# A change to a kernel

A Trainium2 kernel in raw Bass. Each change is traced through the code before it is run; then its result is given, and at the end why.

## The inputs

From the reference program:

~~~python
D_MODEL = 1024
BATCH = 1
SEQ = 512
DEPTH = 1
N_META = 16
SB_BLOCK = 128
PAD = SB_BLOCK - N_META
SB_HEADS = 8
SB_HEAD_DIM = 64
SB_WIDTH = SB_HEADS * SB_HEAD_DIM
DN_HEADS = 8
DN_HEAD_DIM = 64
DN_WIDTH = DN_HEADS * DN_HEAD_DIM
DN_CONV = 4
DN_CHUNK = 64
PEER_HEADS = 8
PEER_N_KEYS = 128
PEER_N_EXPERTS = PEER_N_KEYS * PEER_N_KEYS
PEER_QUERY_DIM = 256
PEER_HALF = PEER_QUERY_DIM // 2
PEER_TOPK = 16
PEER_TOKEN_BLOCK = 256
EPS = 1e-6
IN_SPLITS = [SB_WIDTH, SB_WIDTH, SB_WIDTH, 3 * DN_WIDTH, DN_WIDTH, DN_HEADS, DN_HEADS, D_MODEL, D_MODEL]
IN_COLS = sum(IN_SPLITS)
kernel_name = "hybrid_stickbreak_gdn_peer_block"
_drawn_inputs = setup_inputs
def setup_inputs(seed: int = 0) -> dict:
    key = jax.random.key(seed)
    ks = jax.random.split(key, 20)
    f32 = jnp.float32
    def nrm(k, shape, s):
        return jax.random.normal(k, shape, f32) * s
    dt = jnp.exp(jax.random.uniform(ks[8], (DEPTH, DN_HEADS), f32, np.log(1e-3), np.log(1e-1)))
    return {
        "x": nrm(ks[0], (BATCH, SEQ, D_MODEL), 1.0),
        "meta_tokens": nrm(ks[1], (N_META, D_MODEL), 1.0),
        "norm1_g": 1.0 + nrm(ks[2], (DEPTH, D_MODEL), 0.02),
        "w_in": nrm(ks[3], (DEPTH, D_MODEL, IN_COLS), D_MODEL ** -0.5),
        "sb_q_norm_g": 1.0 + nrm(ks[4], (DEPTH, SB_HEAD_DIM), 0.02),
        "sb_k_norm_g": 1.0 + nrm(ks[5], (DEPTH, SB_HEAD_DIM), 0.02),
        "dn_conv_w": nrm(ks[6], (DEPTH, DN_CONV, 3 * DN_WIDTH), DN_CONV ** -0.5),
        "dn_a_log": jnp.log(jax.random.uniform(ks[7], (DEPTH, DN_HEADS), f32, 1.0, 16.0)),
        "dn_dt_bias": dt + jnp.log(-jnp.expm1(-dt)),
        "dn_out_norm_g": 1.0 + nrm(ks[9], (DEPTH, DN_HEAD_DIM), 0.02),
        "w_sb_out": nrm(ks[10], (DEPTH, SB_WIDTH, D_MODEL), SB_WIDTH ** -0.5),
        "w_dn_out": nrm(ks[11], (DEPTH, DN_WIDTH, D_MODEL), DN_WIDTH ** -0.5),
        "w_o": nrm(ks[12], (DEPTH, D_MODEL, D_MODEL), D_MODEL ** -0.5),
        "norm2_g": 1.0 + nrm(ks[13], (DEPTH, D_MODEL), 0.02),
        "peer_w_q": nrm(ks[14], (DEPTH, D_MODEL, PEER_HEADS * PEER_QUERY_DIM), D_MODEL ** -0.5),
        "peer_sub_keys": nrm(ks[15], (DEPTH, 2, PEER_N_KEYS, PEER_HALF), PEER_HALF ** -0.5),
        "peer_u": nrm(ks[16], (DEPTH, PEER_N_EXPERTS, D_MODEL), D_MODEL ** -0.5),
        "peer_v": nrm(ks[17], (DEPTH, PEER_N_EXPERTS, D_MODEL), 0.5),
    }
def setup_inputs(seed=0):
    import zlib
    import numpy as np
    out = dict(_drawn_inputs(seed))
    spreads = {}
    factors = {'sb_q_norm_g': 4.344, 'sb_k_norm_g': 4.16, 'dn_out_norm_g': 2.833}
    for name, (base, spread) in spreads.items():
        noise = np.random.default_rng([zlib.crc32(name.encode()), seed]).standard_normal(out[name].shape)
        drawn = base * np.exp(spread * noise) if base else spread * noise
        out[name] = __import__('jax').numpy.asarray(drawn.astype(out[name].dtype))
    for name, factor in factors.items():
        out[name] = (out[name] * factor).astype(out[name].dtype)
    return out
~~~

## The kernel

This version passes the check below. Parts that the changes do not touch are left out, as marked.

~~~python
import itertools
import math
from contextlib import ExitStack
import concourse.bass as bass
from concourse import mybir
ALU = mybir.AluOpType
ACT = mybir.ActivationFunctionType
F32 = mybir.dt.float32
F32R = mybir.dt.float32r
F16 = mybir.dt.float16
U32 = mybir.dt.uint32
AX_X = mybir.AxisListType.X
P = 128
D = 1024
DC = D // P
META = 16
SEQ = 512
TOK = META + SEQ
NT = SEQ // P
HEADS = 8
HD = 64
PAIRS = HEADS // 2
EPS = 1e-6
KEYS = 128
TOPK = 16
HK = HEADS * TOPK
# ... lines 27 to 34 left out
class Turn:
    def __init__(self, eng, sem):
        self.eng, self.sem, self.base, self.count = eng, sem, 0, 0
    def __call__(self, instruction):
        self.count += 1
        instruction.then_inc(self.sem, 1)
    def wait(self):
        self.eng.wait_ge(self.sem, self.base + self.count)
# ... lines 43 to 45 left out
def products(nc, out, stationary, moving, first, last):
    (sh, sl), (mh, ml) = stationary, moving
    nc.tensor.matmul(out, sh, mh, start=first, stop=False)
    nc.tensor.matmul(out, sh, ml, start=False, stop=False)
    return nc.tensor.matmul(out, sl, mh, start=False, stop=last)
def constants(nc, ctx, c):
# ... lines 52 to 58 stand in the diff
    c["gains"] = sb(ctx, "gains", [P, DC])
    c["small"] = sb(ctx, "small", [P, 28])
    c["conv_w"] = sb(ctx, "conv_w", [P, 3, PAIRS, 4])
FRONT_RING = 3
MID = TOK // 2
# ... lines 64 to 78 left out
CHUNKS = chunk_list()
# ... lines 80 to 95 left out
A_OFF = {4: 0, 3: 128, 2: 384, 1: 768, 0: 1280}
# ... lines 97 to 99 left out
class Plan:
    def __init__(self):
# ... lines 102 to 106 left out
        self.steps, self.split, self.take = {}, {}, {}
# ... lines 108 to 110 left out
        for at, (i, name, count) in enumerate(order):
            if name == "end":
                count = 8 * len(CHUNKS)
            while count and j < quota[i]:
# ... lines 115 to 119 left out
                k, count = k + n, count - n
# ... lines 121 to 132 left out
def front(nc, c, ap, gates_dram, mixed_dram):
    with ExitStack() as own:
        sb = lambda name, shape, dt=F32: c["sb"](own, name, shape, dt)
        sem = lambda name: own.enter_context(nc.semaphore(name))
        def in_place(name, low_name, shape):
            with ExitStack() as raw:
                whole = c["sb"](raw, name, shape)
            return whole, sb(low_name, shape, F32R)
        c["levels"] = sb("levels", [P, LEVELS, P])
        xh = sb("xh", [P, DC, TOK], F32R)
        x, xl = in_place("x", "xl", [P, DC, TOK])
        ring_h = sb("ring_h", [P, FRONT_RING, DC, P], F32R)
        ring, ring_l = in_place("ring", "ring_l", [P, FRONT_RING, DC, P])
# ... lines 146 to 184 left out
        ml = sb("level_mt", [P, 2, NT + 1, 2, P])
# ... lines 186 to 202 left out
        S = {name: sem(name) for name in names}
# ... lines 204 to 376 left out
        def _(act):
# ... lines 378 to 424 left out
            for i in range(PAIRS):
# ... lines 426 to 488 left out
                for u, (unit, a) in enumerate(UNITS):
# ... lines 490 to 497 left out
                    elif unit == "z":
                        e, kb = ATT[a]
                        r, q0 = tile_rows(kb), first_query(kb)
                        part = az[0:r, a % 2, q0:]
# ... lines 502 to 535 left out
        def _(dve):
            turn = Turn(dve, dve_steps)
# ... lines 538 to 565 left out
            def convolve(i, ws):
                done = {}
# ... lines 568 to 584 left out
            for k in range(DC):
                dve.wait_ge(S["x_hi"], k + 1)
                dve.wait_ge(S["squared"], k + 1)
                inc(nc.vector.scalar_tensor_tensor(out=xl[:, k, :], in0=x[:, k, :], scalar=c["gains"][:, k:k + 1],
                                                   in1=xh[:, k, :].bitcast(F32), op0=ALU.mult, op1=ALU.subtract), "x_lo")
                dve.wait_ge(S["v_hi"], k + 1)
# ... lines 591 to 597 stand in the diff
            dve.wait_ge(S["norm_roots"], 1)
            for t, n in enumerate((1, 2, 3, 4, 0)):
# ... lines 600 to 735 left out
                    inc(nc.vector.tensor_tensor(xx[0:r, n, :, 1, 0:r], both(c["ident"][0:r, 0:r], 2),
                                                ml[0:r, 0, n, :, 0:r], ALU.subtract), "xt_ready")
# ... lines 738 to 795 left out
        def _(pe):
# ... lines 797 to 856 left out
            for i in range(PAIRS):
# ... lines 858 to 895 left out
                    nc.tensor.transpose(bank[:, 4, (n - 1) * P:n * P], kq[:, n, 0, :], c["ident"][:, :])
                    nc.tensor.transpose(bank[:, 2, (n - 1) * P:n * P], act_[:, 2, lo:hi], c["ident"][:, :])
                nc.tensor.transpose(bank[0:META, 5, 0:P], kq[:, 0, 0, 0:META], c["ident"][:, :])
                inc(nc.tensor.transpose(bank[0:META, 5, P:2 * P], act_[:, 2, 0:META], c["ident"][:, :]), "transposed")
# ... lines 900 to 920 left out
                for u, (unit, a) in enumerate(UNITS):
# ... lines 922 to 950 left out
                    elif unit == "z":
# ... lines 952 to 958 left out
                        inc(mm(bank[0:r, a % 2, q0:], kn[half(e), lo:hi], qn[half(e), q0:], start=True, stop=False,
                               skip_group_check=True), "z_scores")
# ... lines 961 to 1003 left out
                for n in range(NT + 1):
                    r = tile_rows(n)
                    if n:
# ... lines 1007 to 1010 left out
                        inc(mm(bank[:, v_bank(n), 0:P], wt[:, n, :], state[:, n, :], start=False, stop=True,
                               skip_group_check=True), "v_new_ready")
                        mm(bank[:, 1, (n - 1) * P:n * P], state[:, n, :], qd[:, n, :], start=True, stop=False,
                           skip_group_check=True)
# ... lines 1015 to 1030 left out
                            inc(last, "o_ready")
                    fill("chain", n, 1)
# ... lines 1033 to 1049 stand in the diff
    N = KEYS
    u_rows, v_dram = ap["peer_u_rows"], ap["peer_v"]
    with ExitStack() as own:
# ... lines 1053 to 1060 stand in the diff
            with ExitStack() as raw_rows:
                mixer_out = c["sb"](raw_rows, "mixer_out", [P, DC, SEQ])
            ol, oh = (c["sb"](one, name, [P, DC, SEQ], F32R) for name in ("ol", "oh"))
            mh_, ml_ = (c["sb"](one, name, [P, DC, SEQ], F32R) for name in ("mixed_hi", "mixed_lo"))
        shared = sb("shared", [P, 2 * HALF_ROWS])
        with ExitStack() as two:
            gates = c["sb"](two, "gates", [P, 2, 2, SEQ])
            parts = c["sb"](two, "gated_parts", [P, 2, 2, SEQ])
            x = c["sb"](two, "x_rows", [P, 2, SEQ])
            sq, sq_sum = c["sb"](two, "h_squares", [P, 2, SEQ]), c["sb"](two, "h_square_sum", [P, SEQ])
# ... lines 1071 to 1087 stand in the diff
            nonlocal at
            size = math.prod(shape)
# ... lines 1090 to 1098 left out
        top = carve([HEADS, TOPK])
        rankf = carve([2, HEADS, TOPK])
# ... lines 1101 to 1116 stand in the diff
        gate_loaded = [sem(f"gate_loaded{k}") for k in range(2)]
        x_loaded = [sem(f"x_again{k}") for k in range(2)]
# ... lines 1119 to 1126 stand in the diff
        def _(sp):
            def load(s):
                r = s % R
                place = raw[:, r, :].rearrange("p (c i) -> p c i", i=P)
                if s >= V:
                    source, place = v_dram[s - V], raw[:, r, :]
                elif s >= U:
                    source = ap["peer_u"][s - U]
                elif s >= QUERY:
                    source = ap["w_q"][s - QUERY]
                else:
                    source = ap["w_mixers"][s] if s < OUT else ap["w_o"][s - OUT]
                sp.dma_start(place, source).then_inc(loaded[r], 16)
            def load_next(s):
                sp.wait_ge(S["lo_done"], s + 1)
                load(s + R)
            def store_acts(j):
# ... lines 1144 to 1152 stand in the diff
                    sp.wait_ge(S["w_lo_done"], j - R + 1)
                sp.wait_ge(acts_stored[r], 16 * (j // R + 1))
                sp.dma_start(acts_in[:, r, :], acts_dram[j]).then_inc(w_loaded[r], 16)
                sp.dma_start(gates_in[:, r, :], gates_dram[j]).then_inc(w_loaded[r], 16)
            load(0)
            for k in range(DC):
                sp.dma_start(mixer_out[:, k, :], mixed[k]).then_inc(mixed_loaded[k], 16)
                if k % 4 == 3:
                    load(k // 4 + 1)
            load(3)
# ... lines 1163 to 1169 stand in the diff
                if j == N:
                    for b in range(2):
                        sp.wait_ge(rows_stored[b], 16 * STORES[b])
                    for w in range(R):
# ... lines 1174 to 1181 stand in the diff
                load_w(j + R)
            for m in range(DC):
                sp.wait_ge(S["y_added"], m + 1)
                sp.dma_start(out[m], h[:, m, :]).then_inc(S["out_stored"], 16)
            sp.wait_ge(S["out_stored"], 16 * DC)
        @block.scalar
        def _(act):
            def hi(s):
                act.wait_ge(loaded[s % R], 16 * (s // R + 1))
                if s >= R:
                    act.wait_ge(S["chunk_used"], s - R + 1)
                nc.scalar.activation(wh[:, s % R, :], raw[:, s % R, :], ACT.Copy).then_inc(S["hi_done"], 1)
            def mixed_row(k):
                act.wait_ge(mixed_loaded[k], 16)
                nc.scalar.activation(oh[:, k, :], mixer_out[:, k, :], ACT.Copy).then_inc(S["mixed_hi"], 1)
            def mix_row(m):
                act.wait_ge(S["mix_ready"], m + 1)
                nc.scalar.activation(mh_[:, m, :], parts[:, m % 2, 0, :], ACT.Copy).then_inc(S["mix_hi"], 1)
            def square(m):
# ... lines 1201 to 1203 left out
                nc.scalar.activation(sq[:, m % 2, :] if m else sq_sum[:, :], h[:, m, :],
                                     ACT.Square).then_inc(S["h_squared"], 1)
# ... lines 1206 to 1212 stand in the diff
                                     ACT.Copy).then_inc(S["score_stored"], 1)
            def gelu(j):
                act.wait_ge(S["chunk_used"], U + j + 1)
                if j >= R:
                    act.wait_ge(acts_stored[j % R], 16 * (j // R))
                nc.scalar.activation(acts[:, j % R, :], ps[:, 6 + j % 2, 0:MANY], ACT.Gelu).then_inc(S["gelu_done"], 1)
            def exponents(i):
# ... lines 1220 to 1226 stand in the diff
                        act.wait_ge(rows_stored[b % 2], 16 * (b // 2))
                    t0 = n * GATE_TOKENS + g * 4
                    nc.scalar.activation(rows[b % 2][:, :, t0:t0 + 4].rearrange("p j t -> p t j"),
                                         ps[:, 4 + g, :].rearrange("p (t j) -> p t j", j=KEYS), ACT.Copy,
# ... lines 1231 to 1236 stand in the diff
            hi(0)
            for k in range(DC):
# ... lines 1239 to 1254 left out
            nc.scalar.activation(rstd[:, :], ps[:, 0, :], ACT.Ln, bias=c["eps"][:, :],
                                 scale=1.0 / D).then_inc(S["root_log"], 1)
# ... lines 1257 to 1259 left out
            for q in range(2 * HEADS):
                hi(QUERY + q + 3)
                if q >= 2:
                    store_scores(q - 2)
                if q < DC:
# ... lines 1265 to 1272 stand in the diff
                if s >= 3:
                    hi(U + s)
                if s < PAIRS_A and s % ROUTE_CHUNKS == ROUTE_CHUNKS - 3:
# ... lines 1276 to 1278 left out
                if s >= 3:
                    gelu(s - 3)
                    if 0 <= s - 3 - PAIRS_A < PAIRS_B:
                        move(s - 3 - PAIRS_A)
            for j in range(N):
                if j + 3 < N:
# ... lines 1285 to 1304 stand in the diff
                for g in range(2):
                    pool.dma_start(gates[:, m % 2, g, :], mix_gates[m + g * DC]).then_inc(gate_loaded[m % 2], 16)
            for m in range(DC):
                if m >= 2:
# ... lines 1309 to 1330 stand in the diff
            def low(s):
                dve.wait_ge(S["hi_done"], s + 1)
                v.tensor_tensor(wl[:, s % R, :], raw[:, s % R, :], wh[:, s % R, :].bitcast(F32),
                                ALU.subtract).then_inc(S["lo_done"], 1)
            def mixed_row(k):
                dve.wait_ge(S["mixed_hi"], k + 1)
                v.tensor_tensor(ol[:, k, :], mixer_out[:, k, :], oh[:, k, :].bitcast(F32),
                                ALU.subtract).then_inc(S["mixed_lo"], 1)
# ... lines 1339 to 1351 left out
            def residual(m):
# ... lines 1353 to 1359 left out
                v.scalar_tensor_tensor(out=ol[:, m, :], in0=h[:, m, :], scalar=gain2(m), in1=oh[:, m, :].bitcast(F32),
                                       op0=ALU.mult, op1=ALU.subtract).then_inc(S["hg_lo"], 1)
            def sum_squares(m):
# ... lines 1363 to 1365 left out
                v.tensor_tensor(sq_sum[:, :], sq_sum[:, :], sq[:, m % 2, :], ALU.add).then_inc(S["h_summed"], 1)
            def norm_row(k):
# ... lines 1368 to 1370 left out
                v.scalar_tensor_tensor(out=normed[:, k % 2, :], in0=h[:, k, :], scalar=gain2(k), in1=rstd[:, :],
# ... lines 1372 to 1378 stand in the diff
                if q >= 2:
                    dve.wait_ge(S["scored"], q - 1)
                v.tensor_tensor(query[:, q % 2, :], ps[:, 2 + q % 2, :], rstd[:, :], ALU.mult).then_inc(S["query_ready"], 1)
            ahead = itertools.chain([None] * 3, range(3, N))
            def low_next():
                j = next(ahead)
                if j is not None:
                    low(U + j)
            count = 0
# ... lines 1388 to 1392 left out
            def best(values, found, index, lo8, middle, end):
# ... lines 1394 to 1400 left out
                if lo8 == 0:
                    end()
                    for x, o in zip(values, found):
                        last = v.match_replace(x, o[:, 0:8], x, -3.0e38)
                    step(last)
# ... lines 1406 to 1415 stand in the diff
                halves = [(hh, k) for hh in range(HEADS) for k in range(2)]
                s = scores[:, i, :, :]
                low_next()
# ... lines 1419 to 1424 left out
                grid = [P, HEADS, TOPK, TOPK]
# ... lines 1426 to 1453 left out
                for k in range(2):
                    v.tensor_reduce(picked[:, k, :].rearrange("p (h k) -> p h k", k=TOPK), square(match[:, k, :, :]),
                                    AX_X, ALU.add)
                low_next()
# ... lines 1458 to 1509 stand in the diff
                if k == 3:
# ... lines 1511 to 1532 left out
            low_next()
# ... lines 1534 to 1539 stand in the diff
            low(V)
# ... lines 1541 to 1545 left out
            for j in range(N):
                if j + 2 < N:
# ... lines 1548 to 1561 stand in the diff
                dve.wait_ge(S["y_done"], m + 1)
                v.tensor_tensor(h[:, m, :], h[:, m, :], ps[:, m, :], ALU.add).then_inc(S["y_added"], 1)
        @block.tensor
        def _(pe):
            def split_weights(s):
                return lambda k: tuple(part[:, s % R, k * P:(k + 1) * P] for part in (wh, wl))
            def mix(m):
                w = split_weights(MIX + m)
                pe.wait_ge(S["lo_done"], MIX + m + 1)
# ... lines 1571 to 1588 left out
            def project_query(q):
# ... lines 1590 to 1604 left out
                last.then_inc(S["chunk_used"], 1)
            def score(q):
# ... lines 1607 to 1609 left out
                for t in range(NT):
                    last = nc.tensor.matmul(ps[:, 4 + q % 2, t * P:(t + 1) * P], query[:, q % 2, t * P:(t + 1) * P],
                                            keys[:, q % 2, :], start=True, stop=True)
# ... lines 1613 to 1633 stand in the diff
                for k in range(3):
                    last = nc.tensor.transpose(ps[:, k, i * P:(i + 1) * P], picked[:, k, :], c["ident"][:, :])
# ... lines 1636 to 1651 stand in the diff
                pe.wait_ge(S["w_lo_done"], j + 1)
                for m in range(DC):
                    if j == 0 and m == 4:
                        pe.wait_ge(S["gates_moved"], 2 * PAIRS_B)
                    if j == 0 and m == 6:
                        pe.wait_ge(S["gelu_done"], N)
                    cols = slice(m * P, (m + 1) * P)
                    last = products(nc, ps[:, m, FEW:], (wh[:, j % R, cols], wl[:, j % R, cols]),
# ... lines 1660 to 1669 stand in the diff
            for m in range(DC):
# ... lines 1671 to 1681 left out
            for j in range(N):
# ... lines 1683 to 1685 left out
                if PAIRS_A <= j < PAIRS_A + PAIRS_B:
                    gates(j - PAIRS_A)
            for j in range(N):
                outputs(j)
# ... lines 1690 to 1696 stand in the diff
        c["dma_sem"] = lambda name: ctx.enter_context(nc.semaphore(name))
        constants(nc, ctx, c)
# ... lines 1699 to 1701 left out
def clear_semaphores(nc):
    numbers = sorted(nc.released_uncleared_semaphores)
    with nc.Block() as block:
        @block.gpsimd
        def _(pool):
            first = 0
            for k, number in enumerate(numbers):
                if k + 1 == len(numbers) or numbers[k + 1] != number + 1:
                    pool.sem_clear(range(numbers[first], number + 1))
                    first = k + 1
def layouts(inputs):
# ... lines 1713 to 1715 left out
    def chunks(m):
        rows, cols = m.shape
# ... lines 1718 to 1722 left out
    col = lambda g: np.concatenate([g, g]).reshape(P, 1)
# ... lines 1724 to 1752 left out
~~~

## The check

Each version is built for the chip and then run in the instruction-level simulator with its race detector on. The run must end, and the outputs must be finite and agree with the reference within bounds. A version can fail by a data race, a semaphore race, a deadlock, NaN or inf, wrong values, a read of memory that it has not written, or a refusal by the build. The simulator fills memory that was never written with NaN and refuses most reads of bytes that still belong to an earlier tile.

## Change 1, to the kernel above

~~~diff
--- before.py
+++ after.py
@@ -52,7 +52,7 @@
     sb = c["sb"]
     for name in ("ones", "negones", "ident", "tri", "neglow", "blocks", "strict"):
         c[name] = sb(ctx, name, [P, P])
-    c["iota"] = sb(ctx, "iota", [P, P], F16)
+    c["iota"] = sb(ctx, "iota", [P, 2 * P], F16)
     c["iotaf"] = sb(ctx, "iotaf", [P, TOPK])
     c["iota_int"] = sb(ctx, "iota_int", [P, P], mybir.dt.int32)
     c["eps"] = sb(ctx, "eps", [P, 1])
@@ -591,7 +591,8 @@
                 inc(nc.vector.tensor_tensor(wv_l[:, k, :], wv[:, k, :], wv_h[:, k, :].bitcast(F32), ALU.subtract), "v_lo")
             turn(nc.vector.tensor_scalar(small[:, 16:17], small[:, 16:17], HD ** -0.5, None, ALU.mult))
             dve.wait_ge(S["consts_ready"], 1)
-            turn(nc.vector.tensor_copy(c["iota"][:, :], c["iota_int"][:, :]))
+            turn(nc.vector.tensor_copy(c["iota"][:, :].rearrange("p (k t) -> p k t", t=2), c["iota_int"][:, :].rearrange(
+                "p (k t) -> p k t", t=1).broadcast_to([P, P, 2])))
             turn(nc.vector.tensor_copy(c["iotaf"][:, :], c["iota_int"][:, 0:TOPK]))
             lo(0)
             lo(1)
@@ -1033,17 +1034,25 @@
                 wait("o_squared", 1)
                 inc(mm(bank[:, 3, :], c["blocks"][:, :], sq[:, 0, 0:SEQ], start=True, stop=True), "o_sum")
                 fill("end")
-FEW = 64
-FOLD = P // FEW
-SLOTS = HK // FOLD
+GROUPS = ((0, 64), (64, 32))
+FEW = sum(count for _, count in GROUPS)
+FIRST_OPS = 48
 MANY = SEQ - FEW
 GATE_TOKENS = 8
-ROUTE_CHUNKS = 15
+ROUTE_CHUNKS = 16
 PAIRS_A = NT * ROUTE_CHUNKS
 PAIRS_B = MANY // GATE_TOKENS
 BLOCK = 64
-STORES = [len(range(b, MANY // BLOCK, 2)) for b in range(2)]
+PER_BLOCK = BLOCK // GATE_TOKENS
+BLOCKS = -(-MANY // BLOCK)
+SHIFT = (BLOCKS * BLOCK - MANY) // GATE_TOKENS
+STORED = MANY - BLOCK
+STORES = [len(range(b, BLOCKS - 1, 2)) for b in range(2)]
 HALF_ROWS = KEYS * BLOCK
+ROW_BANKS = (6, 0)
+FOLDS = sum(P // count for _, count in GROUPS)
+SPREADS = 2 * sum(P // count for _, count in GROUPS)
+GELU_AT = (24, 56)
 MIX, OUT, QUERY, U, V = 0, DC, 2 * DC, 4 * DC, 4 * DC + KEYS
 def back(nc, c, ap, mix_gates, mixed, acts_dram, gates_dram, out):
     R = 4
@@ -1053,8 +1062,9 @@
         sb = lambda name, shape, dt=F32: c["sb"](own, name, shape, dt)
         sem = lambda name: own.enter_context(nc.semaphore(name))
         h = sb("h", [P, DC, SEQ])
-        xh, xl = sb("x2h", [P, DC, SEQ], F32R), sb("x2l", [P, DC, SEQ], F32R)
-        rows_x, fold = sb("few_rows", [P, D]), sb("fold", [P, FEW])
+        xh, xl = sb("x2h", [P, DC, MANY], F32R), sb("x2l", [P, DC, MANY], F32R)
+        rows_x = [sb(f"few_rows{g}", [P, D]) for g in range(len(GROUPS))]
+        fold = sb("fold", [P, FEW])
         raw = sb("raw", [P, R, D])
         wh, wl = sb("expert_hi", [P, R, D], F32R), sb("expert_lo", [P, R, D], F32R)
         with ExitStack() as one:
@@ -1071,17 +1081,22 @@
             rstd, normed = c["sb"](two, "rstd2", [P, SEQ]), c["sb"](two, "normed2", [P, 2, SEQ])
             keys, query = c["sb"](two, "keys", [P, 2, KEYS]), c["sb"](two, "query", [P, 2, SEQ])
         acts = sb("gelu", [P, R, MANY])
-        mh, ml = sb("w_hi", [P, 2, MANY], F32R), sb("w_lo", [P, 2, MANY], F32R)
-        which = sb("few_expert", [P, HK], U32)
-        few_gate, few_act = sb("few_gate", [P, HK]), sb("few_act", [P, SLOTS])
-        first, second, high, low16 = (sb(name, [P, 2, GATE_TOKENS, KEYS], F16)
-                                      for name in ("first_hot", "second_hot", "second_hi", "second_lo"))
+        with ExitStack() as first_half:
+            u_ring = c["sb"](first_half, "u_gathered", [P, 2, D])
+        mh, ml = (sb(name, [P, 2, SEQ], F32R)[:, :, 0:MANY] for name in ("w_hi", "w_lo"))
+        with ExitStack() as second_half:
+            few_ring = c["sb"](second_half, "few_gathered", [P, R, D])
+        hots = [sb(name, [P, 2, GATE_TOKENS // 2, KEYS, 2], F16) for name in ("first_hot", "second_hot", "second_hi",
+                                                                             "second_lo")]
+        first, second, high, low16 = hots
+        few_gate, few_act, which = ([sb(f"{name}{g}", [P, count], dt) for g, (_, count) in enumerate(GROUPS)]
+                                    for name, dt in (("few_gate", F32), ("few_act", F32), ("few_expert", U32)))
+        picked_expert, picked_gate = sb("picked_expert", [P, HK], U32), sb("picked_gate", [P, HK])
         idx = sb("half_index", [P, HEADS, 2, TOPK], U32)
         pos = sb("top_position", [P, HEADS, TOPK], U32)
         rank = sb("half_rank", [P, 2, HEADS, TOPK], U32)
         total = sb("gate_total", [P, HEADS])
-        part16 = sb("gate_part", [P, P], F16)
-        rest = sb("gate_rest", [P, SEQ])
+        cols = sb("hot_cols", [P, 4, SEQ], F16)
         scores = shared[:, HALF_ROWS:].rearrange("p (n s k) -> p n s k", n=NT, k=KEYS)
         at = 0
         def carve(shape):
@@ -1101,16 +1116,23 @@
         picked = carve([3, HK])
         whole = shared[:, at:at + P]
         rows = [shared[:, b * HALF_ROWS:(b + 1) * HALF_ROWS].rearrange("p (j t) -> p j t", t=BLOCK) for b in range(2)]
-        acts_in = shared[:, 0:R * MANY].rearrange("p (r t) -> p r t", t=MANY)
-        gates_in = shared[:, R * MANY:2 * R * MANY].rearrange("p (r t) -> p r t", t=MANY)
-        few_ring = shared[:, 8 * SEQ:8 * SEQ + R * D].rearrange("p (r d) -> p r d", d=D)
-        few_y = shared[:, 8 * SEQ + R * D:8 * SEQ + (R + 1) * D]
+        kept = rows[(BLOCKS - 1) % 2]
+        free = (BLOCKS % 2) * HALF_ROWS
+        acts_in = shared[:, free:free + R * MANY].rearrange("p (r t) -> p r t", t=MANY)
+        free += R * MANY
+        gates_in = shared[:, free:free + R * STORED].rearrange("p (r t) -> p r t", t=STORED)
+        free += R * STORED
+        few_y = [shared[:, free + g * D:free + (g + 1) * D] for g in range(len(GROUPS))]
+        few_ops = [(table, g, m) for table in "uv" for g, (_, count) in enumerate(GROUPS) for m in range(count)]
+        few_last = few_ops[FIRST_OPS:]
+        few_done = lambda table, g: few_ops.index((table, g, GROUPS[g][1] - 1)) + 1
         gain2 = lambda k: c["small"][:, 19 + k:20 + k]
         ps = own.enter_context(nc.psum_tensor("psE", [P, 8, 512], F32))
         loaded = [sem(f"raw_loaded{r}") for r in range(R)]
         acts_stored = [sem(f"acts_stored{r}") for r in range(R)]
         rows_stored = [sem(f"rows_stored{b}") for b in range(2)]
         w_loaded = [sem(f"w_loaded{r}") for r in range(R)]
+        u_gathered = [sem(f"u_gathered{r}") for r in range(2)]
         gathered = [sem(f"few_gathered{r}") for r in range(R)]
         few_spread = sem("few_spread")
         mixed_loaded = [sem(f"mixed_loaded{k}") for k in range(DC)]
@@ -1119,8 +1141,8 @@
         keys_loaded = sem("keys_loaded")
         names = """mixed_hi mixed_lo gate_ready gate_used mix_ready mix_hi mix_lo h_ready h_squared h_summed hg_hi hg_lo
             squares_done root_log rooted x_normed x_hi x_lo rows_turned rows_copied folded query_ready scored score_stored
-            few_picked few_dots few_gelu few_weighted few_added hi_done lo_done chunk_used gelu_done route_steps shifted exped picked_ready turned taken hot_ready
-            high_ready low_ready gates_made gates_moved weighted w_hi_done w_lo_done y_done y_added out_stored""".split()
+            few_picked few_used few_gelu few_weighted hi_done lo_done chunk_used gelu_done route_steps shifted exped picked_ready turned taken hot_ready
+            values_ready gates_made gates_moved weighted w_hi_done w_lo_done y_done y_added out_stored""".split()
         S = {n: sem("e_" + n) for n in names}
         block = own.enter_context(nc.Block())
         @block.sync
@@ -1144,9 +1166,10 @@
                 sp.wait_ge(S["gelu_done"], j + 1)
                 sp.dma_start(acts_dram[j], acts[:, j % R, :]).then_inc(acts_stored[j % R], 16)
             def store_rows(b):
-                sp.wait_ge(S["gates_moved"], 2 * (BLOCK // GATE_TOKENS) * (b + 1))
-                sp.dma_start(gates_dram[:, :, b * BLOCK:(b + 1) * BLOCK].rearrange("j i t -> i j t"),
-                             rows[b % 2]).then_inc(rows_stored[b % 2], 16)
+                sp.wait_ge(S["gates_moved"], 2 * (PER_BLOCK * (b + 1) - SHIFT))
+                t0, t1 = max(b * BLOCK - SHIFT * GATE_TOKENS, 0), (b + 1) * BLOCK - SHIFT * GATE_TOKENS
+                sp.dma_start(gates_dram[:, :, t0:t1].rearrange("j i t -> i j t"),
+                             rows[b % 2][:, :, BLOCK - (t1 - t0):]).then_inc(rows_stored[b % 2], 16)
             def load_w(j):
                 r = j % R
                 if j >= R:
@@ -1163,7 +1186,6 @@
             sp.dma_start(keys[:, :, :], ap["keys"]).then_inc(keys_loaded, 16)
             for s in range(U):
                 load_next(s)
-            per = BLOCK // GATE_TOKENS
             for j in range(N + 3):
                 if j < N:
                     load_next(U + j)
@@ -1174,8 +1196,8 @@
                         load_w(w)
                 if j >= 3:
                     store_acts(j - 3)
-                b, rest_of = divmod(j - PAIRS_A - 4, per)
-                if 1 <= b <= MANY // BLOCK and rest_of == 0:
+                b, rest_of = divmod(j - PAIRS_A - 4 + SHIFT, PER_BLOCK)
+                if 1 <= b < BLOCKS and rest_of == 0:
                     store_rows(b - 1)
             for j in range(N - R):
                 load_next(V + j)
@@ -1206,7 +1228,7 @@
                 nc.scalar.activation(oh[:, m, :], h[:, m, :], ACT.Copy, scale=gain2(m)).then_inc(S["hg_hi"], 1)
             def normed_row(k):
                 act.wait_ge(S["x_normed"], k + 1)
-                nc.scalar.activation(xh[:, k, :], normed[:, k % 2, :], ACT.Copy).then_inc(S["x_hi"], 1)
+                nc.scalar.activation(xh[:, k, :], normed[:, k % 2, FEW:], ACT.Copy).then_inc(S["x_hi"], 1)
             def store_scores(q):
                 act.wait_ge(S["scored"], q + 1)
                 nc.scalar.activation(scores[:, :, q, :], ps[:, 4 + q % 2, :].rearrange("p (t k) -> p t k", k=KEYS),
@@ -1220,7 +1242,7 @@
                 act.wait_ge(S["shifted"], i + 1)
                 nc.scalar.activation(picked[:, 2, :], picked[:, 2, :], ACT.Exp).then_inc(S["exped"], 1)
             def move(p):
-                b, n = divmod(p, BLOCK // GATE_TOKENS)
+                b, n = divmod(p + SHIFT, PER_BLOCK)
                 for g in range(2):
                     act.wait_ge(S["gates_made"], 2 * p + g + 1)
                     if b >= 2 and n == 0 and g == 0:
@@ -1231,6 +1253,8 @@
                                          scale=1.0 / 4096).then_inc(S["gates_moved"], 1)
             def split_w(j):
                 act.wait_ge(S["weighted"], j + 1)
+                if j == 0:
+                    act.wait_ge(S["few_used"], FIRST_OPS)
                 if j >= 2:
                     act.wait_ge(S["chunk_used"], V + j - 1)
                 nc.scalar.activation(mh[:, j % 2, :], acts_in[:, j % R, :], ACT.Copy).then_inc(S["w_hi_done"], 1)
@@ -1265,8 +1289,9 @@
                     normed_row(q)
                 if q == DC + 2:
                     act.wait_ge(S["rows_turned"], DC)
-                    nc.scalar.activation(rows_x[:, :], ps[:, 6:8, :].rearrange("p b d -> p (b d)"),
-                                         ACT.Copy).then_inc(S["rows_copied"], 1)
+                    for g, b in enumerate(ROW_BANKS):
+                        nc.scalar.activation(rows_x[g][:, :], ps[:, b:b + 2, :].rearrange("p b d -> p (b d)"),
+                                             ACT.Copy).then_inc(S["rows_copied"], 1)
             for q in (2 * HEADS - 2, 2 * HEADS - 1):
                 store_scores(q)
             for s in range(N + 3):
@@ -1285,20 +1310,25 @@
                     hi(V + j + 3)
                 if j + 1 < N:
                     split_w(j + 1)
-                if j == 60:
-                    act.wait_ge(S["few_dots"], SLOTS)
-                    nc.scalar.activation(few_act[:, :], few_act[:, :], ACT.Gelu).then_inc(S["few_gelu"], 1)
+                if j in GELU_AT:
+                    g = GELU_AT.index(j)
+                    act.wait_ge(S["few_used"], few_done("u", g))
+                    nc.scalar.activation(few_act[g][:, :], few_act[g][:, :], ACT.Gelu).then_inc(S["few_gelu"], 1)
         @block.gpsimd
         def _(pool):
-            rows_of = lambda table, m: (table, bass.IndirectOffsetOnAxis(ap=which[:, m:m + 1], axis=0))
-            def gather(m):
-                table = u_rows if m < SLOTS else v_dram.rearrange("j i d -> (j i) d")
-                if R <= m < SLOTS + R:
-                    pool.wait_ge(S["few_dots"], m - R + 1)
-                elif m >= SLOTS + R:
-                    pool.wait_ge(S["few_added"], m - SLOTS - R + 1)
-                pool.indirect_dma_start(few_ring[:, m % R, :], None,
-                                        *rows_of(table, m % SLOTS)).then_inc(gathered[m % R], 16)
+            def gather(n):
+                table, g, m = few_ops[n]
+                source = u_rows if table == "u" else v_dram.rearrange("j i d -> (j i) d")
+                k = n - FIRST_OPS
+                if k < 0:
+                    ring, slots, landed, ahead = u_ring, 2, u_gathered, n
+                else:
+                    ring, slots, landed, ahead = few_ring, R, gathered, k
+                r = ahead % slots
+                if ahead >= slots:
+                    pool.wait_ge(S["few_used"], n - slots + 1)
+                pool.indirect_dma_start(ring[:, r, :], None, source,
+                                        bass.IndirectOffsetOnAxis(ap=which[g][:, m:m + 1], axis=0)).then_inc(landed[r], 16)
             for m in range(DC):
                 if m >= 2:
                     pool.wait_ge(S["gate_used"], m - 1)
@@ -1309,22 +1339,17 @@
                     pool.wait_ge(S["h_ready"], m - 1)
                 pool.dma_start(x[:, m % 2, :], ap["xT"][m][:, META:]).then_inc(x_loaded[m % 2], 16)
             pool.wait_ge(S["few_picked"], 2)
-            for f in range(1, FOLD):
-                for part in (which, few_gate):
-                    pool.dma_start(part[f * FEW:(f + 1) * FEW, 0:SLOTS],
-                                   part[0:FEW, f * SLOTS:(f + 1) * SLOTS]).then_inc(few_spread, 16)
-            pool.wait_ge(few_spread, 32 * (FOLD - 1))
-            for p in range(PAIRS_B):
-                pool.wait_ge(S["hot_ready"], 2 * p + 1)
-                t0 = FEW + p * GATE_TOKENS
-                part = rest[:, t0:t0 + GATE_TOKENS].rearrange("p (t a) -> p t a", a=1).broadcast_to(
-                    [P, GATE_TOKENS, KEYS])
-                nc.gpsimd.tensor_tensor(low16[:, p % 2, :, :], second[:, p % 2, :, :], part,
-                                        ALU.mult).then_inc(S["low_ready"], 1)
-            for b in range(2):
-                pool.wait_ge(rows_stored[b], 16 * STORES[b])
-            for m in range(2 * SLOTS):
-                gather(m)
+            for g, (t0, count) in enumerate(GROUPS):
+                for f in range(P // count):
+                    for out_, in_ in ((which[g], picked_expert), (few_gate[g], picked_gate)):
+                        pool.dma_start(out_[f * count:(f + 1) * count, :],
+                                       in_[t0:t0 + count, f * count:(f + 1) * count]).then_inc(few_spread, 16)
+            pool.wait_ge(few_spread, 16 * SPREADS)
+            for n in range(FIRST_OPS):
+                gather(n)
+            pool.wait_ge(S["gates_made"], 2 * PAIRS_B)
+            for n in range(FIRST_OPS, len(few_ops)):
+                gather(n)
         @block.vector
         def _(dve):
             v = nc.vector
@@ -1372,7 +1397,7 @@
                                        op0=ALU.mult, op1=ALU.mult).then_inc(S["x_normed"], 1)
             def norm_low(k):
                 dve.wait_ge(S["x_hi"], k + 1)
-                v.tensor_tensor(xl[:, k, :], normed[:, k % 2, :], xh[:, k, :].bitcast(F32),
+                v.tensor_tensor(xl[:, k, :], normed[:, k % 2, FEW:], xh[:, k, :].bitcast(F32),
                                 ALU.subtract).then_inc(S["x_lo"], 1)
             def take_query(q):
                 dve.wait_ge(S["chunk_used"], QUERY + q + 1)
@@ -1406,10 +1431,11 @@
             def take(i):
                 dve.wait_ge(S["turned"], i + 1)
                 tokens = slice(i * P, (i + 1) * P)
-                v.tensor_scalar(part16[:, :], ps[:, 2, tokens], 4096.0, None, ALU.mult)
+                v.tensor_copy(cols[:, 0, tokens], ps[:, 0, tokens])
+                v.tensor_copy(cols[:, 1, tokens], ps[:, 1, tokens])
+                v.tensor_scalar(cols[:, 2, tokens], ps[:, 2, tokens], 4096.0, None, ALU.mult)
                 step(v.tensor_scalar(whole, ps[:, 2, tokens], 4096.0, None, ALU.mult))
-                v.tensor_copy(ps[:, 3, tokens], part16[:, :])
-                v.tensor_tensor(rest[:, tokens], whole, part16[:, :], ALU.subtract).then_inc(S["taken"], 1)
+                v.tensor_tensor(cols[:, 3, tokens], whole, cols[:, 2, tokens], ALU.subtract).then_inc(S["taken"], 1)
                 dve.wait_ge(S["taken"], i + 1)
             def route(i):
                 nothing = lambda: None
@@ -1458,52 +1484,75 @@
                 dve.wait_ge(S["exped"], i + 1)
                 step(v.tensor_reduce(total[:, :], gate, AX_X, ALU.add))
                 low_next()
+                low_next()
                 step(v.reciprocal(total[:, :], total[:, :]))
                 v.tensor_tensor(gate, gate, total[:, :].rearrange("p (h a) -> p h a", a=1).broadcast_to([P, HEADS, TOPK]),
                                 ALU.mult).then_inc(S["picked_ready"], 1)
                 dve.wait_ge(S["picked_ready"], i + 1)
                 if i == 0:
-                    v.scalar_tensor_tensor(out=which[:, :], in0=picked[:, 1, :], scalar=float(KEYS), in1=picked[:, 0, :],
+                    v.scalar_tensor_tensor(out=picked_expert[:, :], in0=picked[:, 1, :], scalar=float(KEYS), in1=picked[:, 0, :],
                                            op0=ALU.mult, op1=ALU.add).then_inc(S["few_picked"], 1)
-                    v.tensor_copy(few_gate[:, :], picked[:, 2, :]).then_inc(S["few_picked"], 1)
+                    v.tensor_copy(picked_gate[:, :], picked[:, 2, :]).then_inc(S["few_picked"], 1)
                     dve.wait_ge(S["few_picked"], 2)
-            def few_dot(m):
-                dve.wait_ge(gathered[m % R], 16 * (m // R + 1))
-                v.scalar_tensor_tensor(out=few_ring[:, m % R, :], in0=few_ring[:, m % R, :], scalar=1.0, in1=rows_x[:, :],
-                                       op0=ALU.mult, op1=ALU.mult, accum_out=few_act[:, m:m + 1]).then_inc(S["few_dots"], 1)
-            def few_weigh():
-                dve.wait_ge(S["few_gelu"], 1)
-                v.tensor_tensor(few_act[:, :], few_act[:, :], few_gate[:, 0:SLOTS], ALU.mult).then_inc(S["few_weighted"], 1)
-            def few_add(m):
-                dve.wait_ge(gathered[m % R], 16 * ((SLOTS + m) // R + 1))
+            def few_dot(n, ring, r):
+                _, g, m = few_ops[n]
+                v.scalar_tensor_tensor(out=ring[:, r, :], in0=ring[:, r, :], scalar=1.0, in1=rows_x[g][:, :], op0=ALU.mult,
+                                       op1=ALU.mult, accum_out=few_act[g][:, m:m + 1]).then_inc(S["few_used"], 1)
+            def few_add(n, ring, r):
+                _, g, m = few_ops[n]
+                share = few_act[g][:, m:m + 1]
                 if m == 0:
-                    dve.wait_ge(S["few_weighted"], 1)
-                    last = v.tensor_scalar(few_y, few_ring[:, 0, :], few_act[:, 0:1], None, ALU.mult)
+                    dve.wait_ge(S["few_weighted"], g + 1)
+                    last = v.tensor_scalar(few_y[g], ring[:, r, :], share, None, ALU.mult)
                 else:
-                    dve.wait_ge(S["few_added"], m)
-                    last = v.scalar_tensor_tensor(out=few_y, in0=few_ring[:, m % R, :], scalar=few_act[:, m:m + 1],
-                                                  in1=few_y, op0=ALU.mult, op1=ALU.add)
-                last.then_inc(S["few_added"], 1)
+                    dve.wait_ge(S["few_used"], n)
+                    last = v.scalar_tensor_tensor(out=few_y[g], in0=ring[:, r, :], scalar=share, in1=few_y[g], op0=ALU.mult,
+                                                  op1=ALU.add)
+                last.then_inc(S["few_used"], 1)
+            def few_first(n):
+                dve.wait_ge(u_gathered[n % 2], 16 * (n // 2 + 1))
+                few_dot(n, u_ring, n % 2)
+            def few_next(k):
+                dve.wait_ge(gathered[k % R], 16 * (k // R + 1))
+                (few_dot if few_last[k][0] == "u" else few_add)(FIRST_OPS + k, few_ring, k % R)
+            def few_weigh(g):
+                dve.wait_ge(S["few_gelu"], g + 1)
+                v.tensor_tensor(few_act[g][:, :], few_act[g][:, :], few_gate[g][:, :],
+                                ALU.mult).then_inc(S["few_weighted"], 1)
             def one_hot(p):
                 if p >= 2:
                     dve.wait_ge(S["gates_made"], 2 * (p - 1))
                 tokens = slice(FEW + p * GATE_TOKENS, FEW + (p + 1) * GATE_TOKENS)
-                grid = [P, GATE_TOKENS, KEYS]
-                keys = c["iota"][:, :].rearrange("p (a k) -> p a k", a=1).broadcast_to(grid)
-                col = lambda k: ps[:, k, tokens].rearrange("p (t a) -> p t a", a=1).broadcast_to(grid)
-                v.tensor_tensor(second[:, p % 2, :, :], keys, col(1), ALU.is_equal).then_inc(S["hot_ready"], 1)
-                v.tensor_tensor(first[:, p % 2, :, :], keys, col(0), ALU.is_equal).then_inc(S["hot_ready"], 1)
+                grid = [P, GATE_TOKENS // 2, KEYS, 2]
+                keys = c["iota"][:, :].rearrange("p (a k t) -> p a k t", a=1, t=2).broadcast_to(grid)
+                col = lambda k: cols[:, k, tokens].rearrange("p (a b t) -> p a b t", b=1, t=2).broadcast_to(grid)
+                v.tensor_tensor(second[:, p % 2, :, :, :], keys, col(1), ALU.is_equal).then_inc(S["hot_ready"], 1)
+                v.tensor_tensor(first[:, p % 2, :, :, :], keys, col(0), ALU.is_equal).then_inc(S["hot_ready"], 1)
                 dve.wait_ge(S["hot_ready"], 2 * p + 1)
-                v.tensor_tensor(high[:, p % 2, :, :], second[:, p % 2, :, :], col(3), ALU.mult).then_inc(S["high_ready"], 1)
+                v.tensor_tensor(high[:, p % 2, :, :, :], second[:, p % 2, :, :, :], col(2), ALU.mult)
+                v.tensor_tensor(low16[:, p % 2, :, :, :], second[:, p % 2, :, :, :], col(3),
+                                ALU.mult).then_inc(S["values_ready"], 1)
             def weigh(j):
                 dve.wait_ge(w_loaded[j % R], 32 * (j // R + 1))
-                v.tensor_tensor(acts_in[:, j % R, :], acts_in[:, j % R, :], gates_in[:, j % R, :],
-                                ALU.mult).then_inc(S["weighted"], 1)
+                if j == 0:
+                    dve.wait_ge(S["gates_moved"], 2 * PAIRS_B)
+                for part, gate_part in ((acts_in[:, j % R, 0:STORED], gates_in[:, j % R, :]),
+                                        (acts_in[:, j % R, STORED:], kept[:, j, :])):
+                    last = v.tensor_tensor(part, part, gate_part, ALU.mult)
+                last.then_inc(S["weighted"], 1)
             def low_w(j):
                 dve.wait_ge(S["w_hi_done"], j + 1)
                 v.tensor_tensor(ml[:, j % 2, :], acts_in[:, j % R, :], mh[:, j % 2, :].bitcast(F32),
                                 ALU.subtract).then_inc(S["w_lo_done"], 1)
-            v.tensor_tensor(fold[:, :], c["ident"][:, 0:FEW], c["ident"][:, P - FEW:], ALU.add).then_inc(S["folded"], 1)
+            done = 0
+            for t0, few in GROUPS:
+                v.tensor_copy(fold[:, t0:t0 + few], c["ident"][:, 0:few]).then_inc(S["folded"], 1)
+                for f in range(1, P // few):
+                    done += 1
+                    dve.wait_ge(S["folded"], done)
+                    v.tensor_tensor(fold[:, t0:t0 + few], fold[:, t0:t0 + few],
+                                    c["ident"][:, f * few:(f + 1) * few], ALU.add).then_inc(S["folded"], 1)
+                done += 1
             low(0)
             for k in range(DC):
                 mixed_row(k)
@@ -1534,6 +1583,8 @@
             take(NT - 1)
             for p in range(PAIRS_B):
                 one_hot(p)
+                if 2 <= p < 2 + FIRST_OPS:
+                    few_first(p - 2)
                 low_next()
             for j in ahead:
                 low(U + j)
@@ -1548,14 +1599,10 @@
                     weigh(j + 2)
                 if j + 3 < N:
                     low(V + j + 3)
-                if j <= 56:
-                    few_dot(j + j // 8)
-                    if j % 8 == 7:
-                        few_dot(j + j // 8 + 1)
-                elif j == 62:
-                    few_weigh()
-                elif j >= N - SLOTS:
-                    few_add(j - N + SLOTS)
+                if j - 2 in GELU_AT:
+                    few_weigh(GELU_AT.index(j - 2))
+                for k in range(j * len(few_last) // N, (j + 1) * len(few_last) // N):
+                    few_next(k)
                 if j + 1 < N:
                     low_w(j + 1)
             for m in range(DC):
@@ -1613,21 +1660,23 @@
                 last.then_inc(S["scored"], 1)
             def turn_rows(k):
                 pe.wait_ge(S["x_normed"], k + 1)
-                for f in range(FOLD):
-                    last = nc.tensor.matmul(ps[f * FEW:(f + 1) * FEW, 6 + k // 4, (k % 4) * P:(k % 4 + 1) * P],
-                                            normed[:, k % 2, 0:FEW], c["ident"][:, :], start=True, stop=True)
+                for (t0, count), b in zip(GROUPS, ROW_BANKS):
+                    for f in range(P // count):
+                        last = nc.tensor.matmul(
+                            ps[f * count:(f + 1) * count, b + k // 4, (k % 4) * P:(k % 4 + 1) * P],
+                            normed[:, k % 2, t0:t0 + count], c["ident"][:, :], start=True, stop=True)
                 last.then_inc(S["rows_turned"], 1)
             def activations(j):
                 pe.wait_ge(S["lo_done"], U + j + 1)
                 if j == 0:
                     pe.wait_ge(S["x_lo"], DC)
-                    pe.wait_ge(S["rows_copied"], 1)
+                    pe.wait_ge(S["rows_copied"], len(GROUPS))
                 if j >= 2:
                     pe.wait_ge(S["gelu_done"], j - 1)
                 for k in range(DC):
                     cols = slice(k * P, (k + 1) * P)
                     last = products(nc, ps[:, 6 + j % 2, 0:MANY], (wh[:, j % R, cols], wl[:, j % R, cols]),
-                                    (xh[:, k, FEW:], xl[:, k, FEW:]), k == 0, k == DC - 1)
+                                    (xh[:, k, :], xl[:, k, :]), k == 0, k == DC - 1)
                 last.then_inc(S["chunk_used"], 1)
             def turn(i):
                 pe.wait_ge(S["picked_ready"], i + 1)
@@ -1636,16 +1685,16 @@
                 last.then_inc(S["turned"], 1)
             def gates(p):
                 pe.wait_ge(S["hot_ready"], 2 * p + 2)
-                pe.wait_ge(S["high_ready"], p + 1)
-                pe.wait_ge(S["low_ready"], p + 1)
+                pe.wait_ge(S["values_ready"], p + 1)
                 for g in range(2):
                     if p >= 1:
                         pe.wait_ge(S["gates_moved"], 2 * p - 1 + g)
                     for q in range(4):
                         t = g * 4 + q
                         o = ps[:, 4 + g, q * KEYS:(q + 1) * KEYS]
-                        nc.tensor.matmul(o, first[:, p % 2, t, :], high[:, p % 2, t, :], start=True, stop=False)
-                        last = nc.tensor.matmul(o, first[:, p % 2, t, :], low16[:, p % 2, t, :], start=False, stop=True)
+                        of = lambda hot: hot[:, p % 2, t // 2, :, t % 2]
+                        nc.tensor.matmul(o, of(first), of(high), start=True, stop=False)
+                        last = nc.tensor.matmul(o, of(first), of(low16), start=False, stop=True)
                     last.then_inc(S["gates_made"], 1)
             def outputs(j):
                 pe.wait_ge(S["lo_done"], V + j + 1)
@@ -1660,10 +1709,11 @@
                                     (mh[:, j % 2, :], ml[:, j % 2, :]), j == 0, j == N - 1)
                     if j == N - 1:
                         if m == 0:
-                            pe.wait_ge(S["folded"], 1)
-                            pe.wait_ge(S["few_added"], SLOTS)
-                        last = nc.tensor.matmul(ps[:, m, 0:FEW], few_y[:, m * P:(m + 1) * P], fold[:, :], start=False,
-                                                stop=True, skip_group_check=True)
+                            pe.wait_ge(S["folded"], FOLDS)
+                            pe.wait_ge(S["few_used"], len(few_ops))
+                        for g, (t0, count) in enumerate(GROUPS):
+                            last = nc.tensor.matmul(ps[:, m, t0:t0 + count], few_y[g][:, m * P:(m + 1) * P],
+                                                    fold[:, t0:t0 + count], start=False, stop=True, skip_group_check=True)
                         last.then_inc(S["y_done"], 1)
                 if j < N - 1:
                     last.then_inc(S["chunk_used"], 1)
@@ -1690,7 +1740,7 @@
 def build(nc, ap, out):
     gates = nc.dram_tensor("mix_gates", (2 * DC, P, SEQ), F32).ap()
     mixed = nc.dram_tensor("mixed_heads", (DC, P, SEQ), F32).ap()
-    gate_rows = nc.dram_tensor("expert_gates", (KEYS, KEYS, MANY), F32).ap()
+    gate_rows = nc.dram_tensor("expert_gates", (KEYS, KEYS, STORED), F32).ap()
     acts = nc.dram_tensor("expert_acts", (KEYS, KEYS, MANY), F32).ap()
     with ExitStack() as ctx:
         c = {"sb": lambda own, name, shape, dt=F32: own.enter_context(nc.sbuf_tensor(name, shape, dt))}
~~~

### Trace

1. The diff in order.
 - `c["iota"]` becomes [P, 256] F16 and is filled in pairs.
 - The constants become GROUPS ((0,64),(64,32)), FEW 96, MANY 416, PAIRS_B 52, BLOCKS 7, SHIFT 4, STORED 352, STORES [3,3], FOLDS 6, SPREADS 12, ROUTE_CHUNKS 16.
 - `xh`/`xl` shrink to MANY, and `rows_x` is a pair. `u_ring` shares bytes with `mh`/`ml`, and `few_ring` with the hot tiles. `cols` replaces `part16` and `rest`.
 - Block 6 of the gates stays in `rows[0]`; `acts_in`, `gates_in` and `few_y` move.
 - `few_used` and `values_ready` replace four semaphores, and `u_gathered` is added.
 - SP, ACT, Pool, DVE and PE loops follow. PSUM banks 0 and 1 now hold the second group's rows.

2. Does SBUF hold it? Bytes per partition: constants about 4928 with small tiles padded. `h` 16384, `xh`+`xl` 26624, `rows_x` 8192, `fold` 384, `raw` 16384, `wh`+`wl` 32768: 100736. `shared` adds 65536, giving 166272. The tail is `acts` 6656, `mh`+`ml` 8192, hots 16384, the group tiles 1152, picked pair 1024, `idx`/`pos`/`rank` 2560, `total` 32, `cols` 4096: 40096, more than the 37888 of scope `two`. The total is 166272+40096+4928 = 211296. The Trainium skill's SBUF page gives about 208 KiB usable, 212992. It fits by 1696 bytes. `front` grows by 256 bytes; its total cannot be formed.

3. Do the overlays match? `u_ring` is 2*1024*4 = 8192 bytes, exactly `w_hi` plus `w_lo` at [P,2,512]. `few_ring` is 16384 bytes; four hots of 2*4*128*2 F16 are 4096 each, 16384. For `mh`, `split_w(0)` has `act.wait_ge(S["few_used"], FIRST_OPS)`, so 48 dots have finished, and `ml` follows `w_hi_done`. For `few_ring`, Pool waits `gates_made` 104 before op 48, so PE has read all hots and DVE has finished writing them.

4. Regions of `shared`: `kept` is `rows[0]`, 0..8191. `free` starts at 8192; `acts_in` ends at 9856, `gates_in` at 11264, `few_y` at 13312, within 16384. SP waits `rows_stored` 48 and 48 before `load_w`. DVE reaches `few_y` only after `w_loaded`, so the stores from `rows[1]` are over.

5. Block arithmetic. p=0: divmod(4,8) gives b=0, n=4, columns 32..39. `store_rows(0)` waits 2*(8-4)=8 and sends columns 32..63 to tokens 0..31. b=1 waits 24 and sends tokens 32..95. b=5 ends at 352. p=44 gives b=6, n=0, waiting `rows_stored[0]` at 48: stores 0, 2, 4. p=51 fills columns 56..63. SP issues store b-1 at j=64+8b, last at 112; move(12) runs at s=79, after SP's trip 72 could run. No cycle follows. `weigh` uses 352 columns from `gates_in` and 64 from `kept[:, j, :]`, and waits `gates_moved` 104 first.

6. Few operations: 64+32 for u and the same for v, 192. The spreads copy `picked_expert[t0:t0+count, f*count:...]`, f up to 2 and 4, all of tile 0's 128 slots. That is 12 DMAs, and only the full 192 is awaited. Tokens 0..95 lie in tile 0. Every partition of `which[g]` is written before a gather.

7. Rings: gather n=2 waits `few_used` 1; n=47 waits 46. DVE `few_first(0)` waits `u_gathered[0]` 16, `few_first(47)` waits slot 1 at 384. At k=4, n=52, Pool waits 49, so op 48 has freed the slot; `gathered[0]` must reach 32 for it. One semaphore per slot matches the DMA page's warning about two DMAs sharing one. `few_first` runs p=2..49, all 48.

8. Does a gelu meet its data? There are 144 late ops over 128 trips. Op 63 (k=15) falls at j=14, before ACT's 24; op 95 (k=47) at j=42, before 56. Weighing is at 26 and 58; first add of group 0 (k=48) is at j=43, of group 1 (k=112) at j=100. Each `few_add` past m=0 waits `few_used` n, all its predecessors. At m=0 it waits `few_weighted` g+1. PE waits 192.

9. PSUM rows: banks 0, 1, 6, 7. Bank 0 was read by the `Ln`, but `turn_rows` waits `x_normed`, which uses `rstd`. Output partitions start at 0/64 and 0/32/64/96, legal. ACT copies after `rows_turned` 8; `activations(0)` waits `rows_copied` 2. Is `turn(0)`, which writes banks 0..2, later than that? Its call is in left-out lines; it needs `picked_ready` 1, which rests on stored scores, and ACT stores scores 14 and 15 after the q=10 copy. ACT is strict FIFO, so this closes without the hidden call.

10. Final fold: `start=True` at j=0 on `ps[:, m, FEW:]` clears the bits of the whole bank, per the PSUM page. The two few matmuls without start hit columns 0..63 and 64..95 with clear bits and overwrite. `folded` runs 1,2,3,4,5,6 with waits 1,3,4,5; each add sees its predecessor.

11. One-hots: `keys` is value k twice in [4,128,2]; `cols` broadcasts as [a, 1, 2]. PE reads `hot[:, p % 2, t // 2, :, t % 2]`, t=g*4+q, the same token. `high` is unsignalled, but `low16` behind it on DVE carries `values_ready`; the in-order queue covers it. Slot reuse waits `gates_made` 2(p-1), which is slot p-2. `cols[:, 3]` rounds the remainder to F16 as the product did before, so precision is unchanged. In `take`, the subtraction reads `cols[:, 2]` one instruction before the `step`ped one, and that step separates them.

12. Is the `low` pace kept? Another `low_next` after `exped` goes with 16 chunks and an exponents call at s%16 = 13. The other calls of `route` are partly left out. In one-hot p, the PE needs `low` up to 62+p for `gates(p-2)`, and about 64+p have been issued. PAIRS_A+PAIRS_B = 116 stays under 128.

13. Do scopes alias early? `idx`, `which` and `picked_expert` lie over `two`, but `idx` and `picked_expert` are first written in route 0, and `which` only by Pool behind `few_picked` 2, after scores consumed `query` and `keys`. `acts` follows `activations(0)`. No new hazard appears.

14. Weighing: no fault stands. The riskiest access is the ring in the `w_hi`/`w_lo` bytes, closed by the wait for `few_used` 48. What remains uncertain is the left-out route pacing and the front's extra 256 bytes. The forecast is a pass.

Verdict before the run: it passes the check (chance of passing: 83 in 100).

### Result

The version passed the check. It also gave the right result on a Trainium2 chip.

## Why change 1 passed

A near version deadlocked:

~~~text
DeadlockException: Deadlock detected!
simulate(): machine quiescent with 18 timeline(s) still parked — deadlock:
  core 0 I-10180: parked on SemWait { wait: SyncWait { sync_type: semaphore, id: 197, ant_name: Some("e_few_picked"), wait_mode: sem_ge_imm, wait_value: Some(2), wait_reg: None }, receive_overhead_ns: 8 }
  core 0 I-11276: parked on SemWait { wait: SyncWait { sync_type: semaphore, id: 189, ant_name: Some("e_route_steps"), wait_mode: sem_ge_imm, wait_value: Some(33), wait_reg: None }, receive_overhead_ns: 7 }
[cut]
~~~

From that version to this one:

~~~diff
--- before.py
+++ after.py
@@ -1546,11 +1546,11 @@
                                 ALU.subtract).then_inc(S["w_lo_done"], 1)
             done = 0
-            for t0, count in GROUPS:
-                v.tensor_copy(fold[:, t0:t0 + count], c["ident"][:, 0:count]).then_inc(S["folded"], 1)
-                for f in range(1, P // count):
+            for t0, few in GROUPS:
+                v.tensor_copy(fold[:, t0:t0 + few], c["ident"][:, 0:few]).then_inc(S["folded"], 1)
+                for f in range(1, P // few):
                     done += 1
                     dve.wait_ge(S["folded"], done)
-                    v.tensor_tensor(fold[:, t0:t0 + count], fold[:, t0:t0 + count],
-                                    c["ident"][:, f * count:(f + 1) * count], ALU.add).then_inc(S["folded"], 1)
+                    v.tensor_tensor(fold[:, t0:t0 + few], fold[:, t0:t0 + few],
+                                    c["ident"][:, f * few:(f + 1) * few], ALU.add).then_inc(S["folded"], 1)
                 done += 1
             low(0)
~~~

The easiest place to break was a Python name. In the vector function `count = 0` sits above `best` and `take`, and `step(...)` is called in both. The definition of `step` falls in left-out lines; the message indicates that it raises `count` and waits for that value on `e_route_steps`.

The near version wrote `for t0, count in GROUPS:` in that same function, before any routing. `GROUPS` ends with `(64, 32)`, so `count` stayed 32. The first `step` would then raise it to 33 while its instruction raised the semaphore only to 1. The message shows exactly `e_route_steps` parked at 33. DVE never reaches `few_picked`, so the wait for 2 on `e_few_picked`, likely Pool's `pool.wait_ge(S["few_picked"], 2)`, parks too, and the rest follows.

The passing version writes `for t0, few in GROUPS:` and `range(1, P // few)`, so `count` is still 0 when routing starts. Pool's own `for g, (t0, count)` and the pair in `turn_rows` live in other functions and cannot touch it. The fold itself is sound: `folded` reaches 6, equal to `FOLDS`, with waits 1, 3, 4, 5.

The deciding rule comes from the code (Python scoping of a shared counter), confirmed by the message. The near version on a chip: not run.

The trace in hindsight. The forecast was right. Step 10 came closest: it recounted `folded` correctly but never asked whether the loop's names collide with `count`, so the pass was reached without closing the nearest risk.

Step 2 is false: "constants about 4928 with small tiles padded". Seven F32 tiles give 3584, `iota` 512, `iota_int` 512, `iotaf` 64, `conv_w` 192, and `eps`, `gains`, `small` padded 32, 32, 128: 5056. The total is 211424, leaving about 1,400 bytes, not 1696.

Step 12 rested on left-out `low_next` calls ("about 64+p"), and step 9 partly on route 0 waiting for the stored scores, a wait that also falls in left-out lines. The pass settles the doubts about route pacing and the front's added 256 bytes.

To carry over. When a change adds a loop in an engine function whose helpers keep a shared Python counter for semaphore waits, check every new loop variable against that counter's name as well as the semaphore counts inside the loop.
